# A change to a kernel

A Trainium2 kernel in Tile for eight cores. Each change is traced through the code before it is run; then its result is given, and at the end why.

## The reference

~~~python
import jax, jax.numpy as jnp
from jax import lax
import numpy as np
D_MODEL = 1024
BATCH = 1
SEQ = 512
DEPTH = 1
N_ATTN_HEADS = 8
HEAD_DIM = 64
ATTN_WIDTH = N_ATTN_HEADS * HEAD_DIM
POOL_WIDTH = D_MODEL - ATTN_WIDTH
POOL_WINDOWS = (2, 4, 8, 16)
N_POOL_GROUPS = len(POOL_WINDOWS)
POOL_GROUP = POOL_WIDTH // N_POOL_GROUPS
IN_WIDTH = 3 * ATTN_WIDTH + POOL_WIDTH
MOBA_BLOCK = 256
MOBA_TOPK = 3
QUERY_CHUNK = 32
D_FF = 4 * D_MODEL
EPS = 1e-6
kernel_name = "hymba_moba_pool_sqrelu_block"
def _alibi_slopes(n_heads):
    return jnp.asarray(2.0 ** (-8.0 * np.arange(1, n_heads + 1) / n_heads), dtype=jnp.float32)
def rms_norm(x, g):
    xf = x.astype(jnp.float32)
    y = xf * lax.rsqrt(jnp.mean(xf * xf, axis=-1, keepdims=True) + EPS)
    return (y * g.astype(jnp.float32)).astype(x.dtype)
def moba_attention(q, k, v):
    B, H, S, Dh = q.shape
    nb = -(-S // MOBA_BLOCK)
    pad = nb * MOBA_BLOCK - S
    kp = jnp.pad(k, ((0, 0), (0, 0), (0, pad), (0, 0)))
    vp = jnp.pad(v, ((0, 0), (0, 0), (0, pad), (0, 0)))
    kb = kp.reshape(B, H, nb, MOBA_BLOCK, Dh)
    vb = vp.reshape(B, H, nb, MOBA_BLOCK, Dh)
    slopes = _alibi_slopes(H)
    scale = HEAD_DIM ** -0.5
    counts = jnp.asarray(np.clip(S - np.arange(nb) * MOBA_BLOCK, 1, MOBA_BLOCK), dtype=jnp.float32)
    kmean = kb.astype(jnp.float32).sum(axis=3) / counts[:, None]
    pos = jnp.arange(S)
    qblk = pos // MOBA_BLOCK
    gate = jnp.einsum('bhtd,bhnd->bhtn', q.astype(jnp.float32), kmean)
    past = jnp.arange(nb)[None, :] < qblk[:, None]
    gate = jnp.where(past[None, None], gate, -jnp.inf)
    n_sel = max(1, min(MOBA_TOPK, nb - 1))
    _, sel = lax.top_k(gate, n_sel)
    sel_valid = jnp.arange(n_sel)[None, :] < qblk[:, None]
    nc = S // QUERY_CHUNK
    qc = q.reshape(B, H, nc, QUERY_CHUNK, Dh).transpose(2, 0, 1, 3, 4)
    selc = sel.reshape(B, H, nc, QUERY_CHUNK, n_sel).transpose(2, 0, 1, 3, 4)
    validc = sel_valid.reshape(nc, QUERY_CHUNK, n_sel)
    bi = jnp.arange(B)[:, None, None, None]
    hi = jnp.arange(H)[None, :, None, None]
    blk_off = jnp.arange(MOBA_BLOCK)
    def chunk(args):
        c, q_c, sel_c, valid_c = args
        t = c * QUERY_CHUNK + jnp.arange(QUERY_CHUNK)
        own = t[0] // MOBA_BLOCK
        k_own = lax.dynamic_index_in_dim(kb, own, axis=2, keepdims=False)
        v_own = lax.dynamic_index_in_dim(vb, own, axis=2, keepdims=False)
        s_own = own * MOBA_BLOCK + blk_off
        sc_own = jnp.einsum('bhtd,bhsd->bhts', q_c, k_own).astype(jnp.float32) * scale
        dist_own = (t[:, None] - s_own[None, :]).astype(jnp.float32)
        sc_own = sc_own - slopes[:, None, None] * dist_own[None]
        sc_own = jnp.where((s_own[None, :] <= t[:, None])[None, None], sc_own, -jnp.inf)
        k_sel = kb[bi, hi, sel_c]
        v_sel = vb[bi, hi, sel_c]
        s_sel = sel_c[..., None] * MOBA_BLOCK + blk_off
        sc_sel = jnp.einsum('bhtd,bhtrsd->bhtrs', q_c, k_sel).astype(jnp.float32) * scale
        dist_sel = (t[None, None, :, None, None] - s_sel).astype(jnp.float32)
        sc_sel = sc_sel - slopes[None, :, None, None, None] * dist_sel
        sc_sel = jnp.where(valid_c[None, None, :, :, None], sc_sel, -jnp.inf)
        scores = jnp.concatenate(
            [sc_own, sc_sel.reshape(B, H, QUERY_CHUNK, n_sel * MOBA_BLOCK)], axis=-1)
        p = jax.nn.softmax(scores, axis=-1)
        p_own = p[..., :MOBA_BLOCK].astype(v.dtype)
        p_sel = p[..., MOBA_BLOCK:].reshape(B, H, QUERY_CHUNK, n_sel, MOBA_BLOCK).astype(v.dtype)
        out = (jnp.einsum('bhts,bhsd->bhtd', p_own, v_own)
               + jnp.einsum('bhtrs,bhtrsd->bhtd', p_sel, v_sel))
        return out.astype(q.dtype)
    out = lax.map(chunk, (jnp.arange(nc), qc, selc, validc))
    return out.transpose(1, 2, 0, 3, 4).reshape(B, H, S, Dh)
def multiscale_pool(u, w_pool, pool_scale):
    B, S, _ = u.shape
    ug = u.astype(jnp.float32).reshape(B, S, N_POOL_GROUPS, POOL_GROUP)
    cs = jnp.cumsum(ug, axis=1)
    pos = jnp.arange(S)
    outs = []
    for g, w in enumerate(POOL_WINDOWS):
        c = cs[:, :, g]
        prev = jnp.pad(c, ((0, 0), (w, 0), (0, 0)))[:, :S]
        cnt = jnp.minimum(pos + 1, w).astype(jnp.float32)[None, :, None]
        outs.append((c - prev) / cnt - ug[:, :, g])
    mixed = jnp.stack(outs, axis=2)
    y = jnp.einsum('bsgc,gcd->bsgd', mixed, w_pool.astype(jnp.float32))
    y = y.reshape(B, S, POOL_WIDTH) * pool_scale.astype(jnp.float32)
    return y.astype(u.dtype)
def setup_float32(seed: int = 0) -> dict:
    key = jax.random.key(0)
    ks = jax.random.split(key, 12)
    f32 = jnp.float32
    x = jax.random.normal(ks[0], (BATCH, SEQ, D_MODEL), f32)
    norm_mix = 1.0 + 0.02 * jax.random.normal(ks[1], (DEPTH, D_MODEL), f32)
    w_in = jax.random.normal(ks[2], (DEPTH, D_MODEL, IN_WIDTH), f32) * D_MODEL ** -0.5
    w_pool = jax.random.normal(ks[3], (DEPTH, N_POOL_GROUPS, POOL_GROUP, POOL_GROUP), f32) * POOL_GROUP ** -0.5
    pool_scale = 1.0 + 0.02 * jax.random.normal(ks[4], (DEPTH, POOL_WIDTH), f32)
    w_out = jax.random.normal(ks[5], (DEPTH, D_MODEL, D_MODEL), f32) * D_MODEL ** -0.5
    norm_mlp = 1.0 + 0.02 * jax.random.normal(ks[6], (DEPTH, D_MODEL), f32)
    w_up = jax.random.normal(ks[7], (DEPTH, D_MODEL, D_FF), f32) * D_MODEL ** -0.5
    w_down = jax.random.normal(ks[8], (DEPTH, D_FF, D_MODEL), f32) * D_FF ** -0.5
    norm_final = 1.0 + 0.02 * jax.random.normal(ks[9], (D_MODEL,), f32)
    return {"x": x, "norm_mix": norm_mix, "w_in": w_in, "w_pool": w_pool,
            "pool_scale": pool_scale, "w_out": w_out, "norm_mlp": norm_mlp,
            "w_up": w_up, "w_down": w_down, "norm_final": norm_final}
def reference_float32(x, norm_mix, w_in, w_pool, pool_scale, w_out, norm_mlp, w_up, w_down, norm_final):
    B, S, _ = x.shape
    for l in range(DEPTH):
        h = rms_norm(x, norm_mix[l])
        proj = h @ w_in[l]
        q, k, v, u = jnp.split(proj, [ATTN_WIDTH, 2 * ATTN_WIDTH, 3 * ATTN_WIDTH], axis=-1)
        to_heads = lambda t: t.reshape(B, S, N_ATTN_HEADS, HEAD_DIM).transpose(0, 2, 1, 3)
        a = moba_attention(to_heads(q), to_heads(k), to_heads(v))
        a = a.transpose(0, 2, 1, 3).reshape(B, S, ATTN_WIDTH)
        p = multiscale_pool(u, w_pool[l], pool_scale[l])
        x = x + jnp.concatenate([a, p], axis=-1) @ w_out[l]
        h = rms_norm(x, norm_mlp[l])
        x = x + jnp.square(jax.nn.relu(h @ w_up[l])) @ w_down[l]
    return rms_norm(x, norm_final)
_drawn_inputs = setup_float32
def setup_float32(seed=0):
    import zlib
    import numpy as np
    out = dict(_drawn_inputs(seed))
    spreads = {}
    factors = {'norm_mix': 4.136, 'pool_scale': 13.818, 'norm_mlp': 10.974, 'norm_final': 8.157}
    for name, (base, spread) in spreads.items():
        noise = np.random.default_rng([zlib.crc32(name.encode()), seed]).standard_normal(out[name].shape)
        drawn = base * np.exp(spread * noise) if base else spread * noise
        out[name] = __import__('jax').numpy.asarray(drawn.astype(out[name].dtype))
    for name, factor in factors.items():
        out[name] = (out[name] * factor).astype(out[name].dtype)
    return out
def setup_inputs():
    return {k: jnp.asarray(v).astype(jnp.bfloat16) for k, v in setup_float32(0).items()}
def reference(**inputs):
    out = reference_float32(**{k: v.astype(jnp.float32) for k, v in inputs.items()})
    return jax.tree.map(lambda v: v.astype(jnp.bfloat16), out)
~~~

## The kernel

This version passes the check below.

~~~python
import numpy as np
import ml_dtypes
import concourse.bass as bass
import concourse.tile as tile
from concourse import mybir
from concourse.libnrt import Fabric, PhysicalAddress
from concourse.replica_groups import logical_to_physical_core_id
BF = mybir.dt.bfloat16
F32 = mybir.dt.float32
ALU = mybir.AluOpType
ACT = mybir.ActivationFunctionType
AX = mybir.AxisListType
GROUPS = [list(range(8))]
NEG = -1e30
EPS = 1e-6
def input_shard_spec():
    eight = ("core_a", "core_b", "hbm")
    return {
        "w_out": (None, None, eight),
        "w_up": (None, None, eight),
        "w_down": (None, eight, None),
    }
def _consts():
    i = np.arange(128)
    z = np.zeros((128, 240))
    z[i, 112 + i % 16] = 1.0
    q = (i[:, None] % 16 == i[None, :] % 16).astype(np.float64)
    rest = np.concatenate([z, q], axis=1)
    return rest.astype(ml_dtypes.bfloat16)
def _per_core():
    i = np.arange(128)
    pool = np.zeros((8, 128, 272))
    aug = np.zeros((8, 2, 512))
    k = np.arange(512)
    for c in range(8):
        w = (2, 4, 8, 16)[c // 2]
        s, t = i[:, None], i[None, :]
        inside = (s <= t) & (s > t - w)
        eye = (s == t).astype(np.float64)
        pool[c, :, 0:128] = inside / np.minimum(t + 1, w) - eye
        pool[c, :, 128:256] = inside / w - eye
        t16 = i[None, :16]
        pool[c, :, 256:272] = ((s - 128) > t16 - w) / w
        slope = 2.0 ** -(c + 1)
        aug[c, 0] = slope * (k % 256)
        aug[c, 1] = slope * (k // 256 * 256)
    return pool.astype(ml_dtypes.bfloat16), aug.astype(ml_dtypes.bfloat16)
ORDER = """
tr:0.P.0 sq.A.0 gmix_t:1.P ht:2.P gmix_c.V xT.V.0 G.A rs.G.0 pj:3.P.0 sq.A.1 tr:4.P.1 pc.V.0 tr:5.P.2 sq.A.2
xT.V.1 rs.G.1 tq:6.P.0 xT.V.2 pj:7.P.1 ke.A.0 gate.G.0 rs.G.2 qe.V.0 pk:1.P.0 pc.A.1 s:0.P.0 sq.A.3 gate.G.1
tq:2.P.1 tr:3.P.3 pd.V.0 mx.V.0 ke.V.1 pm:4.P.0 pj:5.P.2 qe.V.1 xT.V.3 ex.A.0 rs.G.3 fp:6.P me.A.0 pc.A.2
g2t:7.P nm.V.0 s:1.P.1 fc.A pj:2.P.3 g2c.V mx.V.1 wof.V ex.A.1 tp:0.P.0 tq:4.P.2 pk:3.P.1 qfc.V pc.A.3 pe.V.0
ke.V.2 nm.V.1 pv:5.P.0 ff:7.P.0 pd.A.1 ce.V.0 tq:6.P.3 ff:1.P.1 qe.V.2 we.A.0 ags.G.0 ke.V.3 tp:0.P.1 pm:2.P.1
qe.V.3 s:3.P.2 pe.V.1 we.A.1 s:5.P.3 me.V.1 mx.V.2 pv:4.P.1 pk:6.P.2 ce.A.1 mx.V.3 ex.A.2 ags.G.1 pd.V.2
wo:7.P.0 ex.A.3 nm.V.2 pm:0.P.3 pm:2.P.2 hs.A.0 me.V.3 tp:1.P.2 sl.A.0 nm.V.3 wo:4.P.1 ahs.G.0 gate.G.2 pe.V.2
tp:3.P.3 me.V.2 pv:6.P.2 x2.V.0 pe.V.3 wk:5.P.0 ce.V.2 hs.A.1 up:0.P.0 kc.A.0 ags.G.2 ahs.G.1 x2.V.1 gate.G.3
aks.G.0 wk:1.P.1 pv:2.P.3 re.A.0 kc.V.1 wo:7.P.2 aks.G.1 ce.V.3 ags.G.3 z.V.0 up:3.P.1 hs.A.2 os.V.0 ahs.G.2
x2.V.2 os.V.1 wk:6.P.2 oq:5.P.0 re.A.1 dn:4.P.0.0 kc.V.2 or.V.0 aks.G.2 z.V.1 dn:1.P.0.1 os.V.2 ye.V.0.0
rrs.G.0.0 dn:0.P.1.0 ye.A.0.1 rrs.G.0.1 dn:2.P.1.1 ye.V.1.0 rd.V.0 rrs.G.1.0 wo:7.P.3 ye.A.1.1 up:6.P.2 hs.A.3
rrs.G.1.1 yv.V.0 ahs.G.3 x2.V.3 yg.V.0 fs.V.0 gos.G.0 rd.V.1 grs.G.0 wk:3.P.3 up:5.P.3 re.A.2 rt.V.0 yv.V.1
fa.A.0 kc.V.3 fs.V.1 aks.G.3 fw.V.0 yg.V.1 grs.G.1 sc.V.0.0 sc.A.0.1 gos.G.1 z.V.2 rt.V.1 os.A.3 dn:4.P.2.1
fa.A.1 re.A.3 fw.V.1 st.D.0.0 sc.V.1.1 sc.A.1.0 st.D.0.1 z.V.3 dn:1.P.2.0 ye.V.2.1 rrs.G.2.1 dn:0.P.3.0
st.D.1.1 ye.A.2.0 rrs.G.2.0 st.D.1.0 dn:2.P.3.1 ye.A.3.0 dn:7.P.3.2 ye.A.3.1 dn:6.P.3.3 rrs.G.3.0 ye.A.3.2
oq:3.P.1 rrs.G.3.1 fi:5.P.2.0 ye.A.3.3 rrs.G.3.2 or.V.1 fi.P.2.1 rrs.G.3.3 fi:4.P.3.0 yv.V.2 fi.P.3.1 fs.V.2
fi.P.3.2 fi.P.3.3 yg.V.2 grs.G.2 yv.V.3 gos.G.2 fs.V.3 yg.V.3 grs.G.3 rt.V.2 gos.G.3 fa.A.2 fw.V.2 rt.V.3
sc.V.2.0 fa.A.3 sc.V.2.1 fw.V.3 sc.V.3.0 sc.V.3.1 st.D.2.0 st.D.2.1 st.D.3.0 st.D.3.1
"""
CH = {0: [(0, 512), (512, 1024)], 1: [(0, 512), (512, 1024)], 2: [(0, 512), (512, 1024)], 3: [(0, 512), (512, 768), (768, 896), (896, 1024)]}
RECV = (0, 1, 2, 3)
LAST = 3
NS = {0: 0, 1: 1, 2: 2, 3: 4}
DRED = (0, 1)
SPL = (0, 1, 2)
FW = {}
def kernel(tc: tile.TileContext, ins: dict, outs: list) -> None:
    nc = tc.nc
    x, w_in, w_pool = ins["x"], ins["w_in"], ins["w_pool"]
    w_out, w_up, w_down = ins["w_out"], ins["w_up"], ins["w_down"]
    out = outs[0]
    rest_np = _consts()
    pool_np, aug_np = _per_core()
    rest_d = nc.inline_tensor(rest_np, name="c_rest")
    pool_d = nc.inline_tensor(pool_np, name="c_pool")
    aug_d = nc.inline_tensor(aug_np, name="c_aug")
    from contextlib import ExitStack
    with ExitStack() as es:
        sb = es.enter_context(tc.sbuf_pool(name="sb", bufs=1))
        ps = es.enter_context(tc.psum_pool(name="ps", bufs=1))
        bank = [0]
        def S(shape, dt, name):
            return sb.tile(shape, dt, name=name)
        def P(shape, dt, name):
            return ps.tile(shape, dt, name=name, tag=f"bank{bank[0]}")
        T4 = range(4)
        first = S([128, 256], BF, "first")
        ident, mask = first[:, 0:128], first[:, 128:256]
        rest = S([128, 368], BF, "rest")
        zsel, qbf = rest[:, 0:240], rest[:, 240:368]
        qf = S([128, 128], F32, "qf")
        x_sb = [S([128, 1024], BF, f"x_sb{t}") for t in T4]
        win = S([128, 8, 256], BF, "win")
        graw = S([128, 128], BF, "graw")
        graw2 = S([128, 128], BF, "graw2")
        gmix = S([128, 8], BF, "gmix")
        gexp = S([128, 8, 128], BF, "gexp")
        gps = S([128, 4], BF, "gps")
        gmlp = S([128, 1], F32, "gmlp")
        gfin = S([128, 128], BF, "gfin")
        poolB = S([128, 272], BF, "poolB")
        kaug = S([128, 512], BF, "kaug")
        qaug = [S([128, 128], BF, f"qaug{t}") for t in T4]
        negm = [S([128, 1], F32, f"negm{t}") for t in T4]
        lsum = [S([128, 1], F32, f"lsum{t}") for t in T4]
        linv = [S([128, 1], F32, f"linv{t}") for t in T4]
        prob = [S([128, 512], BF, f"prob{t}") for t in T4]
        pT = [S([128, 4, 128], BF, f"pT{t}") for t in T4]
        wp = S([128, 4, 128], BF, "wp")
        wpT = S([128, 576], BF, "wpT")
        wcat = S([128, 8, 128], BF, "wcat")
        wop = S([128, 4, 128], BF, "wop")
        wup = S([128, 8, 512], BF, "wup")
        wdn = S([128, 4, 1024], BF, "wdn")
        xT = [S([128, 8, 128], BF, f"xT{t}") for t in T4]
        cat = [S([128, 128], BF, f"cat{t}") for t in T4]
        cat_all = [S([128, 8, 128], BF, f"cat_all{t}") for t in T4]
        hs = [S([128, 128], BF, f"hs{t}") for t in T4]
        x2T = [S([128, 128], BF, f"x2T{t}") for t in T4]
        x2k = [S([128, 128], BF, f"x2k{t}") for t in T4]
        h_all = [S([128, 8, 128], BF, f"h_all{t}") for t in T4]
        x2own = [S([128, 128], BF, f"x2own{t}") for t in T4]
        z = [S([128, 4, 128], BF, f"z{t}") for t in T4]
        ysb = [[S([128, c1 - c0], BF, f"ysb{t}{h}") for h, (c0, c1) in enumerate(CH[t])] for t in T4]
        y_rx = [S([128, 8, 128], BF, f"y_rx{t}") if t in DRED else [S([128, c1 - c0], BF, f"y_rx{t}{h}") for h, (c0, c1) in enumerate(CH[t])] for t in T4]
        fin = [S([128, 128], BF, f"fin{t}") for t in T4]
        o_all = [S([128, 8, 128], BF, f"o_all{t}") for t in T4]
        rstd = [S([128, 1], F32, f"rstd{t}") for t in T4]
        warm = S([128, 512], BF, "warm")
        dummy = S([128, 1], F32, "dummy")
        mhalf = S([128, 1], F32, "mhalf")
        epst = S([128, 1], F32, "epst")
        small = es.enter_context(tc.sbuf_pool(name="small", bufs=4))
        mm = nc.tensor.matmul
        vec, act, pool, dma = nc.vector, nc.scalar, nc.gpsimd, nc.sync.dma_start
        es.enter_context(tc.manual_schedule())
        o_ss = {t: S([128, 8, 1], F32, f"o_ss{t}") for t in RECV}
        pool.memset(first[:], 0.0)
        pool.affine_select(out=ident, in_=ident, compare_op=ALU.not_equal, fill=1.0, base=0, pattern=[[-1, 128]], channel_multiplier=1)
        pool.affine_select(out=mask, in_=mask, compare_op=ALU.is_ge, fill=NEG, base=0, pattern=[[-1, 128]], channel_multiplier=1)
        vec.memset(graw[:], 0.0)
        vec.memset(warm[:], 0.0)
        vec.memset(epst[:], EPS)
        vec.memset(graw2[:], 0.0)
        for t in T4:
            vec.memset(o_all[t][:].rearrange("p c f -> p (c f)").bitcast(F32), 0.0)
        shared = [b[t][:] for b in (cat_all, h_all, x2own, o_all) for t in T4] + [b[:] for t in T4 for b in ([y_rx[t]] if t in DRED else y_rx[t])] + [b[:] for b in o_ss.values()]
        cc = es.enter_context(tc.collective(replica_groups=GROUPS, shared_outs=shared, sems=29))
        sources, owed = [], {}
        def send(k, dst, src, halves=1, **kw):
            n = cc.remote_dma_broadcast_einops(dst, src, remote_sem=cc.sems[k], local_sem=cc.sems[28], **kw)
            sources.append(src)
            owed.setdefault(k, []).append((n, dst))
            if len(owed[k]) == halves:
                cc.wait_inc(cc.sems[k], sum(n for n, d in owed[k]), acquire=[d for n, d in owed[k]])
        xr = x[0].rearrange("(t p) d -> p t d", p=128)
        winr = w_in[0].rearrange("(c p) n -> p c n", p=128)
        wupr = w_up[0].rearrange("(c p) f -> p c f", p=128)
        wdnr = w_down[0].rearrange("(m p) n -> p m n", p=128)
        for half in (slice(0, 512), slice(512, 1024)):
            nc.scalar.dma_start(out=x_sb[0][:, half], in_=xr[:, 0, half])
        nc.scalar.dma_start(out=graw[0:8, :], in_=ins["norm_mix"][0].rearrange("(c p) -> c p", p=128))
        pid = nc.sync.partition_id()
        ptid = nc.tensor.partition_id()
        def load_win(s):
            dma(out=win[:, :, 64 * s:64 * s + 64], in_=winr[:, :, bass.ds(pid * 64 + 512 * s, 64)])
        load_win(0)
        load_win(1)
        dma(out=x_sb[1][:], in_=xr[:, 1, :])
        dma(out=kaug[64:66, :], in_=aug_d[bass.ds(pid, 1), :, :].rearrange("o r k -> (o r) k"))
        dma(out=x_sb[2][:], in_=xr[:, 2, :])
        load_win(2)
        load_win(3)
        dma(out=x_sb[3][:], in_=xr[:, 3, :])
        dma(out=poolB[:], in_=pool_d[bass.ds(pid, 1), :, :].rearrange("o p k -> (o p) k"))
        dma(out=wp[:], in_=w_pool[0].rearrange("g c d -> c g d"))
        dma(out=graw2[0:4, :], in_=ins["pool_scale"][0].rearrange("(c p) -> c p", p=128))
        dma(out=graw2[4:5, :], in_=ins["norm_mlp"][0:1, bass.ds(pid * 128, 128)])
        dma(out=wop[:], in_=w_out[0][512:1024].rearrange("(g p) n -> p g n", p=128))
        dma(out=wcat[0:64, :, :], in_=w_out[0][0:512].rearrange("(j p) n -> p j n", p=64))
        dma(out=rest[:], in_=rest_d[:, :])
        dma(out=gfin[:], in_=ins["norm_final"].rearrange("(c o p) -> c o p", o=1, p=128).to_broadcast([8, 16, 128]))
        act.activation(dummy[:], epst[:], ACT.Exp)
        pw = P([128, 512], F32, "pw")
        for i in range(2):
            mm(pw[:], lhsT=warm[:, 0:128], rhs=warm[:], start=True, stop=True)
        pool.memset(mhalf[:], -0.5)
        for t in T4:
            pool.memset(qaug[t][64:96, :], 1.0)
        pool.memset(wpT[:, 0:64], 0.0)
        junk = S([128, 1024], BF, "junk")
        ssx = [S([128, 1], F32, f"ssx{t}") for t in T4]
        sse = [S([128, 1], F32, f"sse{t}") for t in T4]
        qkvu = [S([128, 256], BF, f"qkvu{t}") for t in T4]
        vu_sb = [qkvu[t][:, 128:256] for t in T4]
        relu = [S([128, 4, 128], BF, f"relu{t}") for t in T4]
        sso = S([128, 4], F32, "sso")
        meo = S([128, 4], F32, "meo")
        r2 = S([128, 4], F32, "r2")
        ysum = [S([128, 128], F32, f"ysum{t}") for t in T4]
        yv = [S([128, 128], F32, f"yv{t}") for t in T4]
        ssf = S([128, 4], F32, "ssf")
        mef = S([128, 4], F32, "mef")
        rsf = S([128, 4], F32, "rsf")
        osc = {t: S([128, 1024], BF, f"osc{t}") for t in RECV}
        junkv = S([128, 128], BF, "junkv")
        ph = {}
        def copy(e, dst, srcp):
            if e == "V":
                vec.tensor_copy(dst, srcp)
            else:
                act.copy(dst, srcp)
        def gmix_t(e):
            ph["g"] = P([128, 128], BF, "pg")
            nc.tensor.transpose(ph["g"][:], graw[:], ident)
        def ht(e):
            p = P([128, 512], F32, "ph")
            for i in range(4):
                mm(p[:], lhsT=warm[:, 0:128], rhs=warm[:], start=True, stop=True)
        def gmix_c(e):
            vec.tensor_copy(gmix[:], ph["g"][:, 0:8])
        def G(e):
            copy(e, gexp[:], gmix[:].unsqueeze(2).to_broadcast([128, 8, 128]))
        def sq(e, t):
            act.activation(junk[:], x_sb[t][:], ACT.Square, scale=1.0 / 32, accum_out=ssx[t][:])
        def rs(e, t):
            pool.tensor_scalar(sse[t][:], ssx[t][:], EPS, None, op0=ALU.add)
            pool.tensor_tensor(rstd[t][:], sse[t][:], mhalf[:], op=ALU.pow)
        def tr(e, t):
            pt = ph["tr", t] = P([128, 8, 128], BF, "pt")
            for c in range(8):
                nc.tensor.transpose(pt[:, c, :], x_sb[t][:, 128 * c:128 * c + 128], ident)
        def xT_(e, t):
            gain = gmix[:].unsqueeze(2).to_broadcast([128, 8, 128]) if t == 0 else gexp[:]
            vec.tensor_tensor(xT[t][:], ph["tr", t][:], gain, op=ALU.mult)
        def pj(e, t):
            if t in SPL:
                return pjh(t, 0)
            p = ph["pj", t] = P([128, 256], F32, "pj")
            for c in range(8):
                mm(p[:], lhsT=xT[t][:, c, :], rhs=win[:, c, :], start=c == 0, stop=c == 7)
        def pjh(t, k):
            p = ph["pj", t, k] = P([128, 128], F32, "pj")
            for c in range(8):
                mm(p[:], lhsT=xT[t][:, c, :], rhs=win[:, c, 128 * k:128 * k + 128], start=c == 0, stop=c == 7)
        def pch(e, t, k):
            dst, src = qkvu[t][:, 128 * k:128 * k + 128], ph["pj", t, k][:]
            if e == "V":
                vec.tensor_scalar(dst, src, rstd[t][:], None, op0=ALU.mult)
            else:
                act.activation(dst, src, ACT.Copy, scale=rstd[t][:])
        def pk(e, t):
            pjh(t, 1)
        def pd(e, t):
            pch(e, t, 1)
        def pc(e, t):
            if t in SPL:
                return pch(e, t, 0)
            if e == "V":
                vec.tensor_scalar(qkvu[t][:], ph["pj", t][:], rstd[t][:], None, op0=ALU.mult)
            else:
                act.activation(qkvu[t][:], ph["pj", t][:], ACT.Copy, scale=rstd[t][:])
        def tq(e, t):
            ph["tq", t] = P([128, 128], BF, "tq")
            nc.tensor.transpose(ph["tq", t][:], qkvu[t][:, 0:128], ident)
        def qe(e, t):
            vec.tensor_scalar(qaug[t][0:64, :], ph["tq", t][0:64, :], 0.125, None, op0=ALU.mult)
        def ke(e, t):
            copy(e, kaug[0:64, 128 * t:128 * t + 128], ph["tq", t][64:128, :])
        def s(e, t):
            p = ph["s", t] = P([128, 512], F32, "p_s")
            n = 128 * (t + 1)
            mm(p[:, 0:n], lhsT=qaug[t][0:66, :], rhs=kaug[0:66, 0:n], start=True, stop=False)
            mm(p[:, n - 128:n], lhsT=ident, rhs=mask, start=False, stop=True)
        def mx(e, t):
            vec.tensor_reduce(negm[t][:], ph["s", t][:, 0:128 * (t + 1)], axis=AX.X, op=ALU.max, negate=True)
        def ex(e, t):
            n = 128 * (t + 1)
            act.activation(prob[t][:, 0:n], ph["s", t][:, 0:n], ACT.Exp, bias=negm[t][:], accum_out=lsum[t][:])
        def nm(e, t):
            n = 128 * (t + 1)
            vec.reciprocal(linv[t][:], lsum[t][:])
            vec.tensor_scalar(prob[t][:, 0:n], prob[t][:, 0:n], linv[t][:], None, op0=ALU.mult)
        def tp(e, t):
            p = ph["tp", t] = P([128, 4, 128], BF, "p_t")
            for j in range(t + 1):
                nc.tensor.transpose(p[:, j, :], prob[t][:, 128 * j:128 * j + 128], ident)
        def pe(e, t):
            vec.tensor_copy(pT[t][:, 0:t + 1, :], ph["tp", t][:, 0:t + 1, :])
        def pm(e, t):
            p = ph["pm", t] = P([128, 128], F32, "pm")
            mm(p[:], lhsT=vu_sb[t], rhs=poolB[:, 0:128] if t == 0 else poolB[:, 128:256], start=True, stop=t == 0)
            if t:
                mm(p[:, 0:16], lhsT=vu_sb[t - 1], rhs=poolB[:, 256:272], start=False, stop=True)
        def me(e, t):
            copy(e, cat[t][64:128, :], ph["pm", t][64:128, :])
        def pv(e, t):
            p = ph["pv", t] = P([128, 128], F32, "po")
            for j in range(t + 1):
                mm(p[:], lhsT=vu_sb[j], rhs=pT[t][:, j, :], start=j == 0, stop=j == t)
        def ce(e, t):
            copy(e, cat[t][0:64, :], ph["pv", t][0:64, :])
        def ag_s(e, t):
            send(t, cat_all[t][:], cat[t][:], repeat="R p f -> S p R f")
        def g2t(e):
            ph["g2"] = P([128, 128], BF, "pg2")
            nc.tensor.transpose(ph["g2"][:], graw2[:], ident)
        def g2c(e):
            vec.tensor_copy(gps[:], ph["g2"][:, 0:4])
            vec.tensor_copy(gmlp[:], ph["g2"][:, 4:5])
        def wof(e):
            vec.tensor_tensor(wop[:], wop[:], gps[:].unsqueeze(2).to_broadcast([128, 4, 128]), op=ALU.mult)
        def fp(e):
            ph["fp"] = P([128, 4, 128], BF, "pp")
            for g in T4:
                nc.tensor.transpose(ph["fp"][:, g, :], wp[:, g, :], ident)
        def fc(e):
            copy(e, wpT[:, 64:576], ph["fp"][:].rearrange("p g d -> p (g d)"))
        def ff(e, h):
            pf = ph["ff", h] = P([128, 4, 128], F32, "pf")
            for i in range(4):
                j = 4 * h + i
                mm(pf[:, i, :], lhsT=wpT[:, 64 * j:64 * j + 128], rhs=wop[:, j // 2, :], start=True, stop=True)
        def we(e, h):
            copy(e, wcat[64:128, 4 * h:4 * h + 4, :], ph["ff", h][64:128, :, :])
        def gate(e, i):
            if i < 2:
                pool.memset(wup[0:1, 4 * i:4 * i + 4, 0:1], 0.0)
                for c in (4 * i, 4 * i + 2):
                    dma(out=wup[:, c:c + 2, :], in_=wupr[:, c:c + 2, :])
            else:
                pool.memset(wdn[0:1, 2 * i - 4:2 * i - 2, 0:1], 0.0)
                for m in (2 * i - 4, 2 * i - 3):
                    dma(out=wdn[:, m, :], in_=wdnr[:, m, :])
        def qfc(e):
            vec.tensor_copy(qf[:], qbf)
        def wo(e, t):
            p = ph["wo", t] = P([128, 128], F32, "p_w")
            mm(p[:], lhsT=x_sb[t][:, bass.ds(ptid * 128, 128)], rhs=ident, start=True, stop=False)
            for j in range(8):
                mm(p[:], lhsT=wcat[:, j, :], rhs=cat_all[t][:, j, :], start=False, stop=j == 7)
        def hs_(e, t):
            act.activation(hs[t][:], ph["wo", t][:], ACT.Copy, scale=gmlp[:])
        def x2(e, t):
            vec.tensor_copy(x2T[t][:], ph["wo", t][:])
        def ah_s(e, t):
            send(4 + t, h_all[t][:], hs[t][:], repeat="R p f -> S p R f")
        def wk(e, t):
            ph["wk", t] = P([128, 128], BF, "p_w2")
            nc.tensor.transpose(ph["wk", t][:], x2T[t][:], ident)
        def kc(e, t):
            copy(e, x2k[t][:], ph["wk", t][:])
        def ak_s(e, t):
            send(8 + t, x2own[t][:], x2k[t][:], rearrange="R (S a) f -> S (R a) f")
        def sumsq(e, src, acc):
            if e == "A":
                act.activation(junk[:, 0:128], src, ACT.Square, scale=1.0 / 32, accum_out=acc)
            else:
                vec.scalar_tensor_tensor(junkv[:], src, 1.0 / 1024, src, op0=ALU.mult, op1=ALU.mult, accum_out=acc)
        def os_(e, t):
            sumsq(e, x2own[t][:], sso[:, t:t + 1])
        def oq(e, g):
            p = ph["oq", g] = P([128, 2], F32, "p_q")
            mm(p[:], lhsT=qf[:], rhs=sso[:, 2 * g:2 * g + 2], start=True, stop=True)
        def or_(e, g):
            r = slice(2 * g, 2 * g + 2)
            vec.tensor_scalar(meo[:, r], ph["oq", g][:], EPS, None, op0=ALU.add)
            vec.reciprocal(r2[:, r], meo[:, r])
        def up(e, t):
            p = ph["up", t] = P([128, 4, 128], F32, "p_u")
            for m in range(4):
                for c in range(8):
                    mm(p[:, m, :], lhsT=wup[:, c, 128 * m:128 * m + 128], rhs=h_all[t][:, c, :], start=c == 0, stop=c == 7)
        def re(e, t):
            act.activation(relu[t][:], ph["up", t][:], ACT.Relu)
        def z_(e, t):
            vec.tensor_tensor(z[t][:], relu[t][:], relu[t][:], op=ALU.mult)
        def dn(e, t, h):
            c0, c1 = CH[t][h]
            p = ph["dn", t, h] = P([128, c1 - c0], F32, "p_d")
            for m in range(4):
                mm(p[:], lhsT=z[t][:, m, :], rhs=wdn[:, m, c0:c1], start=m == 0, stop=m == 3)
        def ye(e, t, h):
            copy(e, ysb[t][h][:], ph["dn", t, h][:])
        def rr_s(e, t, h):
            c0, c1 = CH[t][h]
            if t in DRED:
                send(12 + NS[t], y_rx[t][c0 // 8:c1 // 8, :, :], ysb[t][h][:], halves=2, rearrange="R (S a) (c f) -> S (c a) R f",
                     sizes={"f": 128, "a": 16})
            else:
                send(12 + NS[t] + h, y_rx[t][h][:], ysb[t][h][:], rearrange="R (S a) f -> S (R a) f")
        def fi(e, t, h):
            c0, c1 = CH[t][h]
            if h == 0:
                ph["fi", t] = P([128, 128], F32, "p_r")
            for c in range(c0 // 128, c1 // 128):
                mm(ph["fi", t][:], lhsT=zsel[:, 112 - 16 * c:240 - 16 * c], rhs=y_rx[t][h][:, 128 * c - c0:128 * c - c0 + 128], start=c == 0, stop=c == 7)
        def rd(e, t):
            vec.tensor_reduce(ysum[t][:], y_rx[t][:].rearrange("p r f -> p f r"), axis=AX.X, op=ALU.add)
        def yv_(e, t):
            src = ysum[t] if t in DRED else ph["fi", t]
            vec.scalar_tensor_tensor(yv[t][:], src[:], r2[:, t:t + 1], x2own[t][:], op0=ALU.mult, op1=ALU.add)
        def fs(e, t):
            sumsq(e, yv[t][:], ssf[:, t:t + 1])
        def fq(e, g):
            w = FW[g]
            p = ph["fq", g] = P([128, w], F32, "p_q2")
            mm(p[:], lhsT=qf[:], rhs=ssf[:, g:g + w], start=True, stop=True)
        def fa(e, g):
            w = FW.get(g, 1)
            src = ph["fq", g][:] if g in FW else mef[:, g:g + 1]
            act.activation(mef[:, g:g + w], src, ACT.Sqrt, bias=epst[:])
        def fw(e, g):
            w = FW.get(g, 1)
            vec.reciprocal(rsf[:, g:g + w], mef[:, g:g + w])
        def fn(e, t):
            vec.scalar_tensor_tensor(fin[t][:], yv[t][:], rsf[:, t:t + 1], gfin[:], op0=ALU.mult, op1=ALU.mult)
        def yg(e, t):
            vec.tensor_tensor(fin[t][:], yv[t][:], gfin[:], op=ALU.mult)
        def go_s(e, t):
            for arm in tc.SwitchCoreId([mybir.EngineType.Pool], n=128):
                rank = arm.logical % 8
                root = PhysicalAddress.from_phys(logical_to_physical_core_id(arm.logical - rank, arm.node_id_4))
                mask = Fabric.Trn2.reachable_engines(arm.pa.rid, arm.pa.se_id, root.rid, root.se_id)
                engines = [i for i in range(16) if mask >> i & 1]
                cc.remote_dma_fused([
                    bass.RemoteDMATransfer(
                        dma_engine_mask=sum(1 << i for i in engines[c::8]), src=fin[t][16 * c:16 * c + 16, :],
                        dst=bass.Dst(o_all[t][16 * rank:16 * rank + 16, c, :], rid=root.rid, pnc=root.pnc, write_sem=cc.sems[20 + t].sem))
                    for c in range(8)], local_sem=cc.sems[28])
                if t == LAST:
                    cc.wait_inc(cc.sems[28], 4 * len(engines) + 16 * len(sources),
                                acquire_for_writing=sources + [b[:] for b in fin], block_collective=True)
                if rank == 0:
                    cc.wait_inc(cc.sems[20 + t], 4 * 16 + 4 * 8, acquire=[o_all[t][:]])
        def gr_s(e, t):
            send(24 + RECV.index(t), o_ss[t][:], ssf[:, t:t + 1], repeat="R (c a) f -> S (R a) c f", sizes={"a": 16})
        def rt(e, t):
            vec.tensor_reduce(mef[:, t:t + 1], o_ss[t][:].rearrange("p c f -> p (c f)"), axis=AX.X, op=ALU.add)
        def sl(e, t):
            act.activation(dummy[:], epst[:], ACT.Sqrt)
        def sc(e, t, h):
            src = o_all[t][:, 4 * h:4 * h + 4, :].rearrange("p c f -> p (c f)")
            dst = osc[t][:, 512 * h:512 * h + 512]
            if e == "V":
                vec.tensor_scalar(dst, src, rsf[:, t:t + 1], None, op0=ALU.mult)
            else:
                act.activation(dst, src, ACT.Copy, scale=rsf[:, t:t + 1])
        def st(e, t, h=None):
            for b in TOUCH.pop(t, ()):
                nc.sync.keepalive_nop([nc.sync.lower_ap(b)])
            rows = out[0].rearrange("(t p) d -> p t d", p=128)[:, t, :]
            if h is None:
                for arm in tc.SwitchCoreId([mybir.EngineType.SP], n=128):
                    if arm.logical % 8 == 0:
                        dma(out=rows, in_=o_all[t][:].rearrange("p c f -> p (c f)"))
            else:
                piece = slice(512 * h, 512 * h + 512)
                if t == 3:
                    return dma(out=rows[:, piece], in_=osc[t][:, piece])
                for arm in tc.SwitchCoreId([mybir.EngineType.SP], n=128):
                    if arm.logical % 8 == 0:
                        dma(out=rows[:, piece], in_=osc[t][:, piece])
        steps = {"hs": hs_, "os": os_, "or": or_, "z": z_, "yv": yv_, "xT": xT_, "ags": ag_s, "ahs": ah_s, "aks": ak_s,
                 "rrs": rr_s, "gos": go_s, "gmix_t": gmix_t, "ht": ht, "gmix_c": gmix_c, "G": G, "sq": sq, "rs": rs, "tr": tr, "pj": pj, "pc": pc, "tq": tq, "rd": rd, "yg": yg, "grs": gr_s, "sc": sc,
                 "qe": qe, "ke": ke, "s": s, "mx": mx, "ex": ex, "nm": nm, "tp": tp,
                 "pe": pe, "pm": pm, "me": me, "pv": pv, "ce": ce, "g2t": g2t, "g2c": g2c, "wof": wof, "fp": fp, "fc": fc,
                 "ff": ff, "we": we, "gate": gate, "wo": wo, "x2": x2, "wk": wk, "kc": kc, "oq": oq, "up": up, "re": re,
                 "dn": dn, "ye": ye, "fi": fi, "fs": fs, "fq": fq, "fa": fa, "fw": fw, "fn": fn, "st": st, "qfc": qfc, "rt": rt, "sl": sl, "pk": pk, "pd": pd}
        TOUCH = {
            0: [b[:] for t in T4 for b in (cat_all[t], h_all[t], x2own[t])] + [y_rx[t][:] for t in DRED],
            2: [b[:] for t in T4 if t not in DRED for b in y_rx[t]],
            3: [b[:] for b in o_ss.values()],
        }
        for step in ORDER.split():
            f, e, *k = step.split(".")
            f, _, b = f.partition(":")
            bank[0] = int(b) if b else 0
            steps[f](e, *[int(i) for i in k])
~~~

## The check

Each version is built for the chip and then run in the instruction-level simulator with its race detector on. The run must end, and the outputs must be finite and agree with the reference within bounds. A version can fail by a data race, a semaphore race, a deadlock, NaN or inf, wrong values, a read of memory that it has not written, or a refusal by the build. The simulator fills memory that was never written with NaN and refuses most reads of bytes that still belong to an earlier tile. Tile gives a tile its slot at its first write; tiles of one tag take their slots in the order in which the code first writes them, while other ready work may be reordered; a deadlock over slots is found when the kernel is built.

## Change 1, to the kernel above

~~~diff
--- before.py
+++ after.py
@@ -154,7 +154,7 @@
             vec.memset(o_all[t][:].rearrange("p c f -> p (c f)").bitcast(F32), 0.0)
         shared = [b[t][:] for b in (cat_all, h_all, x2own, o_all) for t in T4] + [b[:] for t in T4 for b in ([y_rx[t]] if t in DRED else y_rx[t])] + [b[:] for b in o_ss.values()]
         cc = es.enter_context(tc.collective(replica_groups=GROUPS, shared_outs=shared, sems=29))
-        sources, owed = [], {}
+        sources, owed, stored = [], {}, {}
         def send(k, dst, src, halves=1, **kw):
             n = cc.remote_dma_broadcast_einops(dst, src, remote_sem=cc.sems[k], local_sem=cc.sems[28], **kw)
             sources.append(src)
@@ -210,7 +210,7 @@
         ssf = S([128, 4], F32, "ssf")
         mef = S([128, 4], F32, "mef")
         rsf = S([128, 4], F32, "rsf")
-        osc = {t: S([128, 1024], BF, f"osc{t}") for t in RECV}
+        osc = S([128, 1024], BF, "osc")
         junkv = S([128, 128], BF, "junkv")
         ph = {}
         def copy(e, dst, srcp):
@@ -449,39 +449,29 @@
             act.activation(dummy[:], epst[:], ACT.Sqrt)
         def sc(e, t, h):
             src = o_all[t][:, 4 * h:4 * h + 4, :].rearrange("p c f -> p (c f)")
-            dst = osc[t][:, 512 * h:512 * h + 512]
+            dst = osc[:, 512 * h:512 * h + 512]
             if e == "V":
                 vec.tensor_scalar(dst, src, rsf[:, t:t + 1], None, op0=ALU.mult)
             else:
                 act.activation(dst, src, ACT.Copy, scale=rsf[:, t:t + 1])
         def st(e, t, h=None):
-            for b in TOUCH.pop(t, ()):
-                nc.sync.keepalive_nop([nc.sync.lower_ap(b)])
             rows = out[0].rearrange("(t p) d -> p t d", p=128)[:, t, :]
             if h is None:
                 for arm in tc.SwitchCoreId([mybir.EngineType.SP], n=128):
                     if arm.logical % 8 == 0:
-                        dma(out=rows, in_=o_all[t][:].rearrange("p c f -> p (c f)"))
-            else:
-                piece = slice(512 * h, 512 * h + 512)
-                if t == 3:
-                    return dma(out=rows[:, piece], in_=osc[t][:, piece])
-                for arm in tc.SwitchCoreId([mybir.EngineType.SP], n=128):
-                    if arm.logical % 8 == 0:
-                        dma(out=rows[:, piece], in_=osc[t][:, piece])
+                        dma(out=rows, in_=osc[t][:])
+            else:
+                dma(out=rows[:, 512 * h:512 * h + 512], in_=osc[:, 512 * h:512 * h + 512])
         steps = {"hs": hs_, "os": os_, "or": or_, "z": z_, "yv": yv_, "xT": xT_, "ags": ag_s, "ahs": ah_s, "aks": ak_s,
                  "rrs": rr_s, "gos": go_s, "gmix_t": gmix_t, "ht": ht, "gmix_c": gmix_c, "G": G, "sq": sq, "rs": rs, "tr": tr, "pj": pj, "pc": pc, "tq": tq, "rd": rd, "yg": yg, "grs": gr_s, "sc": sc,
                  "qe": qe, "ke": ke, "s": s, "mx": mx, "ex": ex, "nm": nm, "tp": tp,
                  "pe": pe, "pm": pm, "me": me, "pv": pv, "ce": ce, "g2t": g2t, "g2c": g2c, "wof": wof, "fp": fp, "fc": fc,
                  "ff": ff, "we": we, "gate": gate, "wo": wo, "x2": x2, "wk": wk, "kc": kc, "oq": oq, "up": up, "re": re,
                  "dn": dn, "ye": ye, "fi": fi, "fs": fs, "fq": fq, "fa": fa, "fw": fw, "fn": fn, "st": st, "qfc": qfc, "rt": rt, "sl": sl, "pk": pk, "pd": pd}
-        TOUCH = {
-            0: [b[:] for t in T4 for b in (cat_all[t], h_all[t], x2own[t])] + [y_rx[t][:] for t in DRED],
-            2: [b[:] for t in T4 if t not in DRED for b in y_rx[t]],
-            3: [b[:] for b in o_ss.values()],
-        }
         for step in ORDER.split():
             f, e, *k = step.split(".")
             f, _, b = f.partition(":")
             bank[0] = int(b) if b else 0
             steps[f](e, *[int(i) for i in k])
+        for b in [b[t] for t in T4 for b in (cat_all, h_all, x2own, o_ss)] + [b for t in T4 for b in ([y_rx[t]] if t in DRED else y_rx[t])]:
+            nc.sync.keepalive_nop([nc.sync.lower_ap(b[:])])
~~~

### Trace

1. The hunks, in the diff's order.
 - `sources, owed, stored = [], {}, {}`: adds a dict named `stored`.
 - `osc = S([128, 1024], BF, "osc")`: four [128, 1024] bf16 tiles, one per row tile t, become one tile.
 - `sc`: `dst` becomes `osc[:, 512 * h:512 * h + 512]`, with no index t.
 - `st`: the `TOUCH.pop` loop goes, the `SwitchCoreId` arms of the `h` path go, and the store reads `osc[:, 512 * h:512 * h + 512]` on every core. The `h is None` branch reads `osc[t][:]`.
 - The `TOUCH` dict goes, and a loop of `keepalive_nop` on SP is added after the step loop.
 - No PSUM bank, semaphore number or PSUM tag is altered.

2. `stored`. No printed line reads it after the assignment, so it has no effect on the built program.

3. Space. `S` draws from the pool `sb` with one slot per name. Four tiles of 2048 bytes per partition become one, so 6144 bytes per partition are given back. No space limit can be newly passed.

4. The keepalive loop. Question: does it name all the buffers that `TOUCH` named, and are the indices legal?
 - `TOUCH` named cat_all, h_all and x2own for four t, `y_rx[0]` and `y_rx[1]` as whole tiles, the pieces of `y_rx[2]` (2) and `y_rx[3]` (4), and the four `o_ss` tiles.
 - The new list takes `b[t]` from cat_all, h_all, x2own and o_ss. `o_ss` is a dict with keys from `RECV = (0, 1, 2, 3)`, so each lookup succeeds. The second comprehension gives `[y_rx[t]]` for t in `DRED` and the pieces otherwise.
 - That is 16 + 2 + 2 + 4 = 24 buffers, and 12 + 2 + 6 + 4 = 24 before. The sets match, and the nops come later on the queue, so each buffer is held longer, not shorter. This place is sound on the printed lines.

5. The removed `SwitchCoreId` arms in `st`. Question: do eight cores now write one DRAM region, or does a core read bytes never written?
 - Each core writes `out[0]` of its own argument. The old `t == 3` path already returned an unconditional `dma(out=rows[:, piece], ...)` on all cores, so a store from a core other than rank 0 is into a buffer that tolerates it; whether `out` is per core is not printed, and the text cannot settle it beyond that.
 - On rank 1 to 7 the source is `osc`, written by `sc` from `o_all[t]`. `vec.memset(o_all[t]...bitcast(F32), 0.0)` filled those bytes, so zeros times `rsf` are finite. `rsf` comes from `o_ss`, which every core receives by `gr_s`. No unwritten read arises.
 - The wait on `cc.sems[20 + t]` for rank 0 sits in `go_s`, which is not touched.

6. The `h is None` branch. Every `st` entry in `ORDER` has two numbers, such as `st.D.0.0`, so `osc[t][:]` is never traced.

7. Operands of `sc`. The destination is an SBUF tile at byte offset 0 or 1024, bf16, written by VectorE or ScalarE with source `o_all`. Shape is [128, 512] on both sides. Legal.

8. The sharing of `osc`. Question: is each half read by its store before the next row tile overwrites it? Tile adds the semaphores from the order in which accesses are written in the code, so the order in `ORDER` fixes what a read sees. The relevant entries, in that order:
 - `sc.V.0.0 sc.A.0.1` after `grs.G.1`.
 - `st.D.0.0 sc.V.1.1 sc.A.1.0 st.D.0.1`.
 - `st.D.1.1`, later `st.D.1.0`.
 - `sc.V.2.0`, `sc.V.2.1`, `sc.V.3.0`, `sc.V.3.1`, then `st.D.2.0 st.D.2.1 st.D.3.0 st.D.3.1`.

9. First trip, t = 0. `sc.V.0.0` writes columns 0 to 511 and `sc.A.0.1` writes 512 to 1023. `st.D.0.0` reads 0 to 511 and stores tile 0's first half correctly. `sc.A.1.0` then writes columns 0 to 511; it comes after `st.D.0.0`, so the tracked write-after-read makes it wait for that DMA.
 The second half differs. `sc.V.1.1` writes columns 512 to 1023 from `o_all[1]` times `rsf[:, 1:2]`, and it is traced before `st.D.0.1`. The store `st.D.0.1` therefore takes its dependency on `sc.V.1.1`, and sends tile 1's values to output rows 0 to 127, columns 512 to 1023. With four separate `osc` tiles it read `osc[0]`, which `sc.V.1.1` did not touch.

10. Middle trip, t = 1. `st.D.1.1` reads columns 512 to 1023, last written by `sc.V.1.1`: correct. `st.D.1.0` reads columns 0 to 511, last written by `sc.A.1.0`: correct.

11. Last trips. `sc.V.2.0` and `sc.V.2.1` write both halves from tile 2, with the write-after-read on tile 1's stores ordered. `sc.V.3.0` and `sc.V.3.1` then overwrite both halves from tile 3, before any `st.D.2.x`. So `st.D.2.0` and `st.D.2.1` send tile 3's rows to output rows 256 to 383, and `st.D.3.x` sends the same data to rows 384 to 511. Tile 2's result is stored nowhere.

12. Could this turn into a race or a hang first?
 - Write-after-write on half 1 between `sc.A.0.1` (ScalarE) and `sc.V.1.1` (VectorE) is on one tracked tile, so Tile orders it.
 - SP waits for `sc.V.1.1` at `st.D.0.1`; `sc.V.1.1` needs only `sc.A.0.1` and its own inputs. `sc.V.2.0` waits for `st.D.1.0`, which waits for `sc.A.1.0`, which waits for `st.D.0.0`. No edge returns to a later store, so there is no cycle.
 - The Trainium skill's DMA page says that the full completion increment means the data has landed, so a scale step that waits on a store does not overwrite bytes still being read.

13. Weighing. The overwrites in steps 9 and 11 follow from the fixed step order and occur on every schedule. The values stored are finite outputs of other rows, and rows of random activations differ far beyond any rounding. The forecast is a clean run with wrong rows: the second half of rows 0 to 127 and all of rows 256 to 383.

Verdict before the run: it gives wrong values (chance of passing: 2 in 100).

### Result

The version gave wrong values.

~~~text
AssertionError: relative error 7.963556e-01 > 2e-2
assert 0.7963556410756837 < 0.02
~~~

## Trying a fix

Steps 9 and 11 found it: the relative error 7.963556e-01, against the bound 2e-2, comes from `sc` overwriting the single `osc` before `st.D.0.1`, `st.D.2.0` and `st.D.2.1`. Moving those stores ahead in `ORDER` keeps one tile; the untraced `osc[t][:]` is mended too.

~~~diff
--- before.py
+++ after.py
@@ -60,9 +60,9 @@
 rrs.G.1.1 yv.V.0 ahs.G.3 x2.V.3 yg.V.0 fs.V.0 gos.G.0 rd.V.1 grs.G.0 wk:3.P.3 up:5.P.3 re.A.2 rt.V.0 yv.V.1
 fa.A.0 kc.V.3 fs.V.1 aks.G.3 fw.V.0 yg.V.1 grs.G.1 sc.V.0.0 sc.A.0.1 gos.G.1 z.V.2 rt.V.1 os.A.3 dn:4.P.2.1
-fa.A.1 re.A.3 fw.V.1 st.D.0.0 sc.V.1.1 sc.A.1.0 st.D.0.1 z.V.3 dn:1.P.2.0 ye.V.2.1 rrs.G.2.1 dn:0.P.3.0
+fa.A.1 re.A.3 fw.V.1 st.D.0.0 st.D.0.1 sc.V.1.1 sc.A.1.0 z.V.3 dn:1.P.2.0 ye.V.2.1 rrs.G.2.1 dn:0.P.3.0
 st.D.1.1 ye.A.2.0 rrs.G.2.0 st.D.1.0 dn:2.P.3.1 ye.A.3.0 dn:7.P.3.2 ye.A.3.1 dn:6.P.3.3 rrs.G.3.0 ye.A.3.2
 oq:3.P.1 rrs.G.3.1 fi:5.P.2.0 ye.A.3.3 rrs.G.3.2 or.V.1 fi.P.2.1 rrs.G.3.3 fi:4.P.3.0 yv.V.2 fi.P.3.1 fs.V.2
 fi.P.3.2 fi.P.3.3 yg.V.2 grs.G.2 yv.V.3 gos.G.2 fs.V.3 yg.V.3 grs.G.3 rt.V.2 gos.G.3 fa.A.2 fw.V.2 rt.V.3
-sc.V.2.0 fa.A.3 sc.V.2.1 fw.V.3 sc.V.3.0 sc.V.3.1 st.D.2.0 st.D.2.1 st.D.3.0 st.D.3.1
+sc.V.2.0 fa.A.3 sc.V.2.1 st.D.2.0 st.D.2.1 fw.V.3 sc.V.3.0 sc.V.3.1 st.D.3.0 st.D.3.1
 """
 CH = {0: [(0, 512), (512, 1024)], 1: [(0, 512), (512, 1024)], 2: [(0, 512), (512, 1024)], 3: [(0, 512), (512, 768), (768, 896), (896, 1024)]}
@@ -460,5 +460,5 @@
                 for arm in tc.SwitchCoreId([mybir.EngineType.SP], n=128):
                     if arm.logical % 8 == 0:
-                        dma(out=rows, in_=osc[t][:])
+                        dma(out=rows, in_=osc[:])
             else:
                 dma(out=rows[:, 512 * h:512 * h + 512], in_=osc[:, 512 * h:512 * h + 512])
~~~

Each half of `osc` is now stored before the next row tile's `sc` writes it, so all eight pieces carry their own rows. VectorE and ScalarE wait for stores whose inputs were traced earlier, which closes no cycle. Space and semaphore totals stay as they were. The unconditional stores and the final keepalive loop already ran to the comparison, so a hidden second fault is unlikely. Chance of passing: 93 in 100.

The patched version passed the check.

The run confirms that moving the three stores ahead in `ORDER` cures the wrong rows with one `osc` and unguarded stores; the patched version was not run on a chip. It adds waits: `sc.V.1.1` now waits for `st.D.0.1`, and `sc.V.3.0` and `sc.V.3.1` wait for tile 2's stores. The `osc[:]` hunk sits in a branch that no `ORDER` entry reaches, so it is unproven, and `stored` stays unused.

## Why change 1 failed

By the code and the language, dependencies follow written order: a store waits for the latest writer of its columns that is written before it, even when that writer belongs to another row tile, so no race arises. Before the change, a separate `osc` for each t kept the interleaved scales and stores apart. A chip would give wrong values too: the instruction order itself stores the wrong rows.

The trace in hindsight. The forecast before the run was right, and steps 9 and 11 decided it. Recounted, step 3's 6144 bytes and step 4's 24 buffers on each side hold.

Step 5 rested on something not printed, whether `out` is private to each core. The kernel before the change already made the unguarded store for `t == 3`, and the patched version passed with unguarded stores for all four row tiles, so the check accepts them. Step 12's finding of no race and no cycle agrees with a first run that ended in a value comparison.

To carry over. When per-tile buffers are merged into one, walk the fixed step order and check that every read of a tile's columns, here its store, is written before the next tile's producer of the same columns; tracked dependencies follow that order and cannot restore overwritten data.
